# A change to a kernel

A Trainium2 kernel in Tile. Each change is traced through the code before it is run; then its result is given, and at the end why.

## The reference

~~~python
import jax, jax.numpy as jnp
from jax import lax
import numpy as np
D_MODEL = 1024
BATCH = 1
SEQ = 1024
DEPTH = 1
N_META = 16
CHUNK = 64
META_PAD = (-N_META) % CHUNK
DN_HEADS = 8
DN_DK = 128
DN_DV = 128
DN_QK = DN_HEADS * DN_DK
DN_VW = DN_HEADS * DN_DV
DN_CONV = 5
SC_WIDTH = 1024
SC_CONV = 3
D_FF = -(-8 * D_MODEL // (3 * 256)) * 256
RMS_EPS = 1e-6
L2_EPS = 1e-6
SPLIT_SIZES = [DN_QK, DN_QK, DN_VW, DN_VW, 2 * DN_HEADS, 2 * DN_HEADS,
               SC_WIDTH, SC_WIDTH, SC_WIDTH, D_MODEL, D_MODEL]
W_IN_COLS = sum(SPLIT_SIZES)
SPLIT_POINTS = list(np.cumsum(SPLIT_SIZES)[:-1].tolist())
kernel_name = "hybrid_deltanet_shortconv_encoder"
def rmsnorm(x, w):
    xf = x.astype(jnp.float32)
    y = xf * lax.rsqrt(jnp.mean(xf * xf, axis=-1, keepdims=True) + RMS_EPS)
    return (y * w.astype(jnp.float32)).astype(x.dtype)
def l2norm(t):
    return t * lax.rsqrt(jnp.sum(t * t, axis=-1, keepdims=True) + L2_EPS)
def depthwise_conv_centred(x, w):
    K, C = w.shape
    r = K // 2
    return lax.conv_general_dilated(
        x, w[:, None, :].astype(x.dtype), window_strides=(1,), padding=[(r, r)],
        dimension_numbers=("NWC", "WIO", "NWC"), feature_group_count=C)
def chunk_gated_delta_rule(q, k, v, g, beta):
    Bsz, T, H, dk = q.shape
    dv = v.shape[-1]
    N = T // CHUNK
    def chunks(t):
        return t.reshape(Bsz, N, CHUNK, H, t.shape[-1]).transpose(0, 1, 3, 2, 4)
    q, k, v = chunks(q), chunks(k), chunks(v)
    g = g.reshape(Bsz, N, CHUNK, H).transpose(0, 1, 3, 2)
    beta = beta.reshape(Bsz, N, CHUNK, H).transpose(0, 1, 3, 2)
    g = jnp.cumsum(g, axis=-1)
    tri = jnp.tril(jnp.ones((CHUNK, CHUNK), dtype=bool))
    strict = jnp.tril(jnp.ones((CHUNK, CHUNK), dtype=bool), -1)
    decay = jnp.exp(jnp.where(tri, g[..., :, None] - g[..., None, :], -jnp.inf))
    kk = jnp.einsum("bnhid,bnhjd->bnhij", k, k)
    lmat = jnp.where(strict, beta[..., :, None] * kk * decay, 0.0)
    a = lmat + jnp.eye(CHUNK, dtype=lmat.dtype)
    rhs = jnp.concatenate([v * beta[..., None], k * (beta * jnp.exp(g))[..., None]], axis=-1)
    sol = lax.linalg.triangular_solve(a, rhs, left_side=True, lower=True, unit_diagonal=True)
    u, w = sol[..., :dv], sol[..., dv:]
    qk = jnp.einsum("bnhid,bnhjd->bnhij", q, k) * decay
    q_dec = q * jnp.exp(g)[..., None]
    g_last = g[..., -1]
    k_dec = k * jnp.exp(g_last[..., None] - g)[..., None]
    xs = tuple(jnp.moveaxis(t, 1, 0) for t in (qk, q_dec, k_dec, u, w, jnp.exp(g_last)))
    def step(S, inp):
        qk_c, qd_c, kd_c, u_c, w_c, gl_c = inp
        v_new = u_c - jnp.einsum("bhcd,bhde->bhce", w_c, S)
        o_c = (jnp.einsum("bhcd,bhde->bhce", qd_c, S)
               + jnp.einsum("bhij,bhje->bhie", qk_c, v_new))
        S = S * gl_c[..., None, None] + jnp.einsum("bhcd,bhce->bhde", kd_c, v_new)
        return S, o_c
    S0 = jnp.zeros((Bsz, H, dk, dv), jnp.float32)
    _, o = lax.scan(step, S0, xs)
    return o.transpose(1, 0, 3, 2, 4).reshape(Bsz, T, H, dv)
def gated_deltanet_bidir(q, k, v, z, b_raw, a_raw, conv_w, A_log, dt_bias, norm_w):
    Bsz, L, _ = q.shape
    f32 = jnp.float32
    qkv = jax.nn.silu(depthwise_conv_centred(jnp.concatenate([q, k, v], axis=-1), conv_w)).astype(f32)
    qc, kc, vc = jnp.split(qkv, [DN_QK, 2 * DN_QK], axis=-1)
    qc = l2norm(qc.reshape(Bsz, L, DN_HEADS, DN_DK)) * (DN_DK ** -0.5)
    kc = l2norm(kc.reshape(Bsz, L, DN_HEADS, DN_DK))
    vc = vc.reshape(Bsz, L, DN_HEADS, DN_DV)
    beta = jax.nn.sigmoid(b_raw.astype(f32)).reshape(Bsz, L, 2, DN_HEADS)
    g = -jnp.exp(A_log.astype(f32)) * jax.nn.softplus(
        a_raw.astype(f32).reshape(Bsz, L, 2, DN_HEADS) + dt_bias.astype(f32))
    def pad(t):
        return jnp.pad(t, [(0, 0), (META_PAD, 0)] + [(0, 0)] * (t.ndim - 2))
    qp, kp, vp, bp, gp = pad(qc), pad(kc), pad(vc), pad(beta), pad(g)
    o_fwd = chunk_gated_delta_rule(qp, kp, vp, gp[:, :, 0], bp[:, :, 0])
    def flip(t):
        return jnp.flip(t, axis=1)
    o_bwd = flip(chunk_gated_delta_rule(flip(qp), flip(kp), flip(vp), flip(gp[:, :, 1]), flip(bp[:, :, 1])))
    o = (o_fwd + o_bwd)[:, META_PAD:]
    o = o * lax.rsqrt(jnp.mean(o * o, axis=-1, keepdims=True) + RMS_EPS) * norm_w.astype(f32)
    o = o * jax.nn.silu(z.reshape(Bsz, L, DN_HEADS, DN_DV).astype(f32))
    return o.reshape(Bsz, L, DN_VW).astype(z.dtype)
def setup_inputs(seed: int = 0) -> dict:
    key = jax.random.key(seed)
    ks = jax.random.split(key, 20)
    f32 = jnp.float32
    def nrm(k, shape, scale):
        return jax.random.normal(k, shape, f32) * scale
    x = jax.random.normal(ks[0], (BATCH, SEQ, D_MODEL), f32)
    meta_tokens = nrm(ks[1], (N_META, D_MODEL), 1.0)
    norm1_w = 1.0 + nrm(ks[2], (DEPTH, D_MODEL), 0.02)
    w_in = nrm(ks[3], (DEPTH, D_MODEL, W_IN_COLS), D_MODEL ** -0.5)
    dn_conv_w = nrm(ks[4], (DEPTH, DN_CONV, DN_QK * 2 + DN_VW), DN_CONV ** -0.5)
    A_log = jnp.log(jax.random.uniform(ks[5], (DEPTH, 2, DN_HEADS), f32, 1.0, 16.0))
    dt = jnp.exp(jax.random.uniform(ks[6], (DEPTH, 2, DN_HEADS), f32, np.log(1e-3), np.log(1e-1)))
    dt_bias = dt + jnp.log(-jnp.expm1(-dt))
    dn_norm_w = 1.0 + nrm(ks[7], (DEPTH, DN_DV), 0.02)
    sc_conv_w = nrm(ks[8], (DEPTH, SC_CONV, SC_WIDTH), SC_CONV ** -0.5)
    w_branch_dn = nrm(ks[9], (DEPTH, DN_VW, D_MODEL), DN_VW ** -0.5)
    w_branch_sc = nrm(ks[10], (DEPTH, SC_WIDTH, D_MODEL), SC_WIDTH ** -0.5)
    w_out = nrm(ks[11], (DEPTH, D_MODEL, D_MODEL), D_MODEL ** -0.5)
    norm2_w = 1.0 + nrm(ks[12], (DEPTH, D_MODEL), 0.02)
    w_gate_up = nrm(ks[13], (DEPTH, D_MODEL, 2 * D_FF), D_MODEL ** -0.5)
    w_down = nrm(ks[14], (DEPTH, D_FF, D_MODEL), D_FF ** -0.5)
    final_norm_w = 1.0 + nrm(ks[15], (D_MODEL,), 0.02)
    return {"x": x, "meta_tokens": meta_tokens, "norm1_w": norm1_w, "w_in": w_in,
            "dn_conv_w": dn_conv_w, "A_log": A_log, "dt_bias": dt_bias, "dn_norm_w": dn_norm_w,
            "sc_conv_w": sc_conv_w, "w_branch_dn": w_branch_dn, "w_branch_sc": w_branch_sc,
            "w_out": w_out, "norm2_w": norm2_w, "w_gate_up": w_gate_up, "w_down": w_down,
            "final_norm_w": final_norm_w}
def reference(x, meta_tokens, norm1_w, w_in, dn_conv_w, A_log, dt_bias, dn_norm_w,
              sc_conv_w, w_branch_dn, w_branch_sc, w_out, norm2_w, w_gate_up, w_down,
              final_norm_w):
    Bsz = x.shape[0]
    meta = jnp.broadcast_to(meta_tokens[None].astype(x.dtype), (Bsz, N_META, x.shape[-1]))
    h_res = jnp.concatenate([meta, x], axis=1)
    for l in range(DEPTH):
        h = rmsnorm(h_res, norm1_w[l])
        proj = h @ w_in[l]
        (q, k, v, z, b_raw, a_raw, sc_b, sc_c, sc_x, gate_a, gate_b) = jnp.split(proj, SPLIT_POINTS, axis=-1)
        o_dn = gated_deltanet_bidir(q, k, v, z, b_raw, a_raw, dn_conv_w[l], A_log[l], dt_bias[l], dn_norm_w[l])
        y_a = o_dn @ w_branch_dn[l]
        y_b = (sc_b * depthwise_conv_centred(sc_c * sc_x, sc_conv_w[l])) @ w_branch_sc[l]
        merged = jax.nn.sigmoid(gate_a) * y_a + jax.nn.sigmoid(gate_b) * y_b
        h_res = h_res + merged @ w_out[l]
        h2 = rmsnorm(h_res, norm2_w[l])
        gu = h2 @ w_gate_up[l]
        h_res = h_res + (jax.nn.silu(gu[..., :D_FF]) * gu[..., D_FF:]) @ w_down[l]
    out = rmsnorm(h_res, final_norm_w)
    return out[:, N_META:]
_drawn_inputs = setup_inputs
def setup_inputs(seed=0):
    import zlib
    import numpy as np
    out = dict(_drawn_inputs(seed))
    spreads = {}
    factors = {'meta_tokens': 3.73,
     'norm1_w': 2.724,
     'dn_norm_w': 29.639,
     'norm2_w': 13.373,
     'final_norm_w': 8.189}
    for name, (base, spread) in spreads.items():
        noise = np.random.default_rng([zlib.crc32(name.encode()), seed]).standard_normal(out[name].shape)
        drawn = base * np.exp(spread * noise) if base else spread * noise
        out[name] = __import__('jax').numpy.asarray(drawn.astype(out[name].dtype))
    for name, factor in factors.items():
        out[name] = (out[name] * factor).astype(out[name].dtype)
    return out
~~~

## The kernel

This version passes the check below. Parts that the changes do not touch are left out, as marked.

~~~python
from contextlib import ExitStack
import concourse.bass as bass
import concourse.tile as tile
from concourse import mybir
from concourse.masks import make_identity
from concourse._compat import with_exitstack
F32 = mybir.dt.float32
F32R = mybir.dt.float32r
I32 = mybir.dt.int32
AF = mybir.ActivationFunctionType
ALU = mybir.AluOpType
PSUM = bass.MemoryType.PSUM
DRAM = bass.MemoryType.DRAM
P = 128
D = 1024
KT = 8
SEQ = 1024
META = 16
L = SEQ + META
C0 = 48
LP = C0 + L
H = 8
NC = 8
# ... lines 24 to 27 left out
OQ, OK, OV, OZ, OBA, OSB, OSC, OSX, OGA, OGB = (
    0, 1024, 2048, 3072, 4096, 4128, 5152, 6176, 7200, 8224)
class Clock:
    def __init__(self):
        self.T = {e: 0.0 for e in ("pe", "dve", "act", "pool", "sp")}
        self.end = dict(self.T)
        self.seen, self.tags, self.free = {}, {}, {}
        self.table, self.ring, self.stalls = 0, 0.0, 0.0
    def region(self, ap):
        t, a = ap.tensor, ap.ap
        key = t.name
        if key not in self.seen:
# ... lines 40 to 51 left out
        p, lo = divmod(ap.offset, a[0][0])
        return key, p, p + a[0][1], lo, lo + 1 + sum(s * (n - 1) for s, n in a[1:])
    def known(self, ap, write=False, e=None):
        key, p0, p1, lo, hi = self.region(ap)
        t = self.free.get(key, 0.0) if write else 0.0
        for r in self.seen[key]:
            if r[0] < p1 and p0 < r[1] and r[2] < hi and lo < r[3]:
                t = max(t, 0.0 if e == "pe" == r[6] else r[4], r[5] if write or ap.space == PSUM and e != r[6] else 0.0)
        return t
    def note(self, ap, write, end, e):
        key, p0, p1, lo, hi = self.region(ap)
# ... lines 63 to 117 left out
    def did(self, e, op, a, kw):
        aps = [x for x in a if hasattr(x, "tensor") and hasattr(x, "ap")]
# ... lines 120 to 125 left out
        ready = max([self.known(x, False, e) for x in ins] + [self.known(x, True, e) for x in outs])
        if e == "sp":
# ... lines 128 to 144 left out
            end = land + 100
        else:
# ... lines 147 to 157 left out
            end = start + took
        self.end[e] = end
# ... lines 160 to 165 left out
        self.engine, self.name, self.clock = engine, name, clock
# ... lines 167 to 178 left out
def encoder_layer(ctx: ExitStack, tc: tile.TileContext, x, meta, norm1_w, w_in,
                  dn_conv_w, A_log, dt_bias, dn_norm_w, sc_conv_w, w_bdn, w_bsc,
                  w_out, norm2_w, w_gu, w_down, final_w, out):
    clock = Clock()
    nc = Engines(tc.nc, clock)
    x, out = x[0], out[0]
    w_in, w_bdn, w_bsc, w_out, w_gu, w_down = (
# ... lines 186 to 188 left out
    wp = ctx.enter_context(tc.tile_pool(name="wp", bufs=2))
    ap_ = ctx.enter_context(tc.tile_pool(name="ap", bufs=1))
    ps = ctx.enter_context(tc.tile_pool(name="ps", bufs=3, space=PSUM))
    dr = ctx.enter_context(tc.tile_pool(name="dr", bufs=1, space=DRAM))
    cnt = {"n": 0}
    def uid(s):
        cnt["n"] += 1
        return f"{s}_{cnt['n']}"
    def s4(n=1024):
        return tp.tile([P, 1024], F32, tag="s4", name=uid("s4"), bufs=4)[:, :n]
# ... lines 199 to 205 left out
        lock["bank"] = ps.tile([P, 512], F32, tag="v", name=uid("pv"), bufs=1)
        return lock["bank"]
    rot = {"i": 0, "later": False}
    def psany():
        rot["i"] += 1
        return (psm, psm, psm, psd, psd, pss, pss, psv)[rot["i"] % 8]()
# ... lines 212 to 214 left out
    def transpose(dst, src, n=P):
        nc.tensor.transpose(dst, src, ident[:n, :n])
    def split(hi, lo, src):
        nc.scalar.copy(hi, src)
        nc.vector.tensor_tensor(out=lo, in0=src, in1=hi.bitcast(F32), op=ALU.subtract)
# ... lines 220 to 223 left out
        return pool.tile(shape, F32, tag=tag, name=uid("raw"), bufs=1)
# ... lines 225 to 228 left out
    def wload(src, c0, n=P):
        wh, wl, raw = staged([P, KT, P])
# ... lines 231 to 233 left out
    def wrows(src, r0):
        wh, wl, raw = staged([P, KT * P])
# ... lines 236 to 238 left out
    def dense(po, w, xx, t0, n, m=P):
        wh, wl = w
        xh, xl = xx
        for k in range(KT):
            xhk, xlk = xh[k], xl[k]
            mm(po[:m, :n], wh[:, k, :m], xhk[:, t0:t0 + n], start=(k == 0), stop=False)
            mm(po[:m, :n], wh[:, k, :m], xlk[:, t0:t0 + n], start=False, stop=False)
            mm(po[:m, :n], wl[:, k, :m], xhk[:, t0:t0 + n], start=False, stop=(k == KT - 1))
    minus_half = keep.tile([P, 9], F32, name="minus_half")
    nc.gpsimd.memset(minus_half, -0.5)
    def rsqrt(y, a, plus=None):
# ... lines 250 to 259 left out
    def sub(out, a, b):
        nc.vector.tensor_tensor(out=out, in0=a, in1=b, op=ALU.subtract)
    def norm_T(t, rs, hn):
# ... lines 263 to 281 left out
        b22, t1, t2, t3 = (m[:, :, c] for m in m32)
# ... lines 283 to 287 left out
    def turn_T2(c):
        b21h, b21l = (m[:, :, c].bitcast(F32) for m in mov["B21"])
        t2 = m32[2][:, :, c]
        sub(t2, b21h, t2)
        nc.vector.tensor_tensor(out=t2, in0=t2, in1=b21l, op=ALU.add)
    p_d = [dr.tile([P, SEQ], F32, name=f"p_d{i}") for i in range(KT)]
    yc_d = [dr.tile([P, SEQ], F32, name=f"yc_d{i}") for i in range(KT)]
    ta_d = [dr.tile([P, SEQ], F32, name=f"ta_d{i}") for i in range(KT)]
    tb_d = [dr.tile([P, SEQ], F32, name=f"tb_d{i}") for i in range(KT)]
    z_d = [dr.tile([P, SEQ], F32, name=f"z_d{i}") for i in range(H)]
    o_d = [dr.tile([P, SEQ], F32, name=f"o_d{i}") for i in range(KT)]
    xn_d = [dr.tile([P, D], F32, name=f"xn_d{i}") for i in range(KT)]
    cols = keep.tile([P, 25], F32, name="cols")
    def low(shape, dtype=F32R):
        return [ap_.tile([P, n, *shape], dtype, tag=f"al{i}", name=uid("al")) for i, n in enumerate((4, 2, 2))]
    def eighths(tiles):
        return [t[:, i] for t in tiles for i in range(t.shape[1])]
    low_tiles = low([LP])
    high_tiles = [ap_.tile([P, 4, LP], F32R, tag=f"ah{i}", name=f"hTh{i}") for i in range(2)]
    hx = eighths(high_tiles), eighths(low_tiles)
    ph1 = ctx.enter_context(ExitStack())
    c1 = ph1.enter_context(tc.tile_pool(name="c1", bufs=1))
    d1 = ph1.enter_context(tc.tile_pool(name="d1", bufs=1))
    HALF = ((0, 520), (520, 520))
    QCH = ((0, 336), (336, 320), (656, 384))
    QUERY = ((14, 322), *QCH[1:])
# ... lines 314 to 320 stand in the diff
        return on("dve")
# ... lines 322 to 328 stand in the diff
        def step(self):
            t0 = T["dve"]
            r = next(self.gen, "end")
            if r == "end":
                self.done = True
            else:
                self.ready = r
            return T["dve"] - max(t0, T["pe"])
    lanes = {"conv": [], "short": [], "fs": [], "norm": []}
    spent = {"conv": 0.0, "short": 0.0, "fs": 0.0, "norm": 0.0}
    def enqueue(lane, gen):
        j = Job(gen)
        if not lanes[lane]:
            spent[lane] = max(spent[lane], min(spent.values()))
        lanes[lane].append(j)
        return j
    def force(job):
        lock["forced"] = True
        for q in lanes.values():
            if job in q:
                while not job.done:
                    while not q[0].done:
                        q[0].step()
                    q.pop(0)
        lock["forced"] = False
    WEIGHT = {"conv": 1.0, "short": 1.0, "fs": 4.0, "norm": 0.1}
    rest = []
    t_h = {n: dr.tile([P, 4, 512], F32, name=f"sum_{n}") for n in ("T1", "T2", "T3", "T4")}
    def block_sums():
        a, b = (d1.tile([P, 2, L], F32, tag="kq", name=uid("tt"), bufs=3).rearrange("p a t -> p (a t)")[:, :2048]
                .rearrange("p (k t) -> p k t", k=4) for _ in range(2))
        first = slice(C0 + META, C0 + META + 512)
        second = slice(C0 + META + 512, C0 + META + 1024)
# ... lines 362 to 403 left out
    def dense_steps(po, w, xx, t0, n, sweep=False):
# ... lines 405 to 408 left out
        if sweep:
            order.sort(key=lambda e: e[1])
        for i, (k, j) in enumerate(order):
# ... lines 412 to 417 left out
    def later(t, f):
        late.append((t, f))
        if not rot["later"]:
            run_late(True)
    def run_late(flush=False):
        while late and (flush or late[0][0] <= T["pe"]):
            late.pop(0)[1]()
    raws = []
    def row_buffer():
        if len(raws) >= 3:
            force(raws[-3])
        return d1.tile([P, 1044], F32, tag="ra", name=uid("ra"), bufs=3)
    held_halves = set()
    next_half = [0]
    def free_halves():
# ... lines 433 to 439 stand in the diff
        if hold:
            held_halves.add(i)
            return t, i
        return t
    def conv_job(raw, dst, col, st_, first):
        for h0, hn in ((first, 520 - first), HALF[1]):
            acc = dst[:, h0:h0 + hn]
            while st_["rows"] < h0 + hn + 4:
                yield max(T["pe"], T["dve"]) + 300
            yield after(raw[:, h0:h0 + hn + 4], acc)
            for t in (0, 1, 3, 4):
                nc.vector.scalar_tensor_tensor(out=acc, in0=raw[:, h0 + t:h0 + t + hn], scalar=wc[:, t, col:col + 1],
# ... lines 452 to 459 left out
    def u_qkv(h, i, w):
        st_ = heads[h]
        col = (8 + h, h, 16 + h)[i]
        raw = None
        sub = {"rows": 0}
        for ci, (t0, n) in enumerate(QUERY if i == 1 else QCH):
            po = psm()
            yield from dense_steps(po, w, hx, t0, n, sweep=(h == i == ci == 0))
            if raw is None:
# ... lines 469 to 474 left out
                dst = (st_["kq"][:, 0], st_["kq"][:, 1], st_["vT"])[i]
                raw = row_buffer()
# ... lines 477 to 479 left out
            def evict(raw=raw, dst=dst, po=po, t0=t0, n=n, ci=ci):
# ... lines 481 to 484 left out
            if ci == 1:
                job = enqueue("conv", conv_job(raw, dst, col, sub, META if i == 1 else 0))
                raws.append(job)
        key = ("tk", "tq", "tv")[i]
        def watch():
            return job.done
        st_[key] = watch
    def short_job(cx, j):
        for i in range(2):
            while not free_halves():
                yield T["pe"] + 200
            yc, held = half_buffer(True)
# ... lines 497 to 505 left out
            nc.sync.dma_start(yc_d[j][:, 512 * i:512 * i + 512], yc[:, :512])
            held_halves.discard(held)
    def u_short(j, i, w):
        st_ = shorts[j]
        if i < 2:
            for t0, n in ((14, 322), (336, 320), (656, 384)):
                po = psm()
                yield from dense_steps(po, w, hx, t0, n)
                if "cx" not in st_:
                    st_["cx"] = row_buffer()
                    nc.gpsimd.memset(st_["cx"][:, 1026:1028], 0.0)
                    raws.append(Job(iter(())))
                sl = st_["cx"][:, t0 - 14:t0 - 14 + n]
                def evict(sl=sl, po=po, n=n):
                    if i == 0:
                        nc.scalar.copy(sl, po[:, :n])
                    else:
                        nc.vector.tensor_tensor(out=sl, in0=po[:, :n], in1=sl, op=ALU.mult)
                later(pe(), evict)
            if i == 1:
                run_late(True)
                st_["job"] = enqueue("short", short_job(st_["cx"], j))
                raws[st_["ri"]] = st_["job"]
# ... lines 529 to 535 stand in the diff
                    T["pe"] += 100
                    yield
                yc, held = half_buffer(True)
                nc.sync.dma_start(yc, yc_d[j][:, 512 * i2:512 * i2 + 512])
                po = psm()
                yield from dense_steps(po, w, hx, META + 512 * i2, 512)
                def evict(yc=yc, held=held, po=po, i2=i2):
                    nc.vector.tensor_tensor(out=yc, in0=po, in1=yc, op=ALU.mult)
                    nc.sync.dma_start(p_d[j][:, 512 * i2:512 * i2 + 512], yc)
                    held_halves.discard(held)
                later(pe(), evict)
    def u_z(h, w):
        for i in range(2):
            po = psm()
            yield from dense_steps(po, w, hx, META + 512 * i, 512)
            def evict(po=po, i=i):
# ... lines 552 to 555 left out
            later(pe(), evict)
    def cs(c):
        return slice(META + c * P, META + (c + 1) * P)
    B = lambda b: slice(32 * b, 32 * b + 32)
# ... lines 560 to 614 left out
    def g_norm(h, st_):
# ... lines 616 to 624 left out
        def square(src, dst, p=P):
# ... lines 626 to 628 left out
        def tok(c2):
# ... lines 630 to 639 left out
        nxt = tok(0)
# ... lines 641 to 649 left out
        for c2 in range(4):
            pt, t = nxt
            if c2 < 3:
                nxt = tok(c2 + 1)
# ... lines 654 to 683 left out
        ready = lambda c: (c, 0) in st_["exp"] and (c, 1) in st_["exp"]
# ... lines 685 to 722 left out
    def g_inv(h, st_):
        NP = st_["NP"]
        yield from take("inv")
        E = psv().rearrange("p (d c i) -> p d c i", d=2, c=NC)
# ... lines 727 to 745 left out
        job = enqueue("fs", fs_job(h, fN, fP))
        while not job.done:
            yield T["pe"] + 100
        XT = dn.tile([P, 2, 512], F32, tag="fN", name=uid("XT"))
# ... lines 750 to 759 left out
        pairs = ((0, 0, 1), (0, 2, 3), (1, 1, 0), (1, 3, 2))
        T2 = dn.tile([P, NC, 32], F32, tag="T2", name=uid("T2"))
# ... lines 762 to 793 left out
        lo, hi = slice(0, 64), slice(64, 128)
        T3 = XT[:, 0].rearrange("p (c i) -> p c i", c=NC)
# ... lines 796 to 831 left out
    def g_scan(h, st_):
# ... lines 833 to 841 left out
        O = st_["O"] = dn.tile([P, NC, P], F32, tag="o", name=uid("o"), bufs=2)
        oacc = [O[:, c] for c in range(NC)]
        bank = newbank()
# ... lines 845 to 856 left out
        for i in range(NC):
# ... lines 858 to 861 left out
            b1 = newbank()
# ... lines 863 to 877 left out
            b2 = newbank()
# ... lines 879 to 898 left out
            t2 = pe()
# ... lines 900 to 915 left out
            for d in range(2):
                c = cd[d]
                eg = eG[:, c, hd[d]:hd[d] + 1]
                first = c not in seen
# ... lines 920 to 937 left out
    def g_out(h, st_):
# ... lines 939 to 950 left out
        job = enqueue("norm", norm())
# ... lines 952 to 954 left out
        while not heads[h].get("z"):
            yield T["pe"] + 300
        for c4 in range(2):
            oT = O[:, 4 * c4:4 * c4 + 4]
# ... lines 959 to 961 left out
            yield clock.known(z_, True)
            nc.sync.dma_start(z_, z_d[h][:, c4 * 512:(c4 + 1) * 512])
            for c in range(4):
                nc.scalar.activation(oacc[4 * c4 + c], oacc[4 * c4 + c], AF.Copy, scale=y[:, 4 * c4 + c:4 * c4 + c + 1])
                t = A()
            scaled_heads += c4
# ... lines 968 to 970 left out
            for c in range(4):
                transpose(pt[:, c], oacc[4 * c4 + c])
            yield max(pe(), after(z_))
            nc.vector.scalar_tensor_tensor(out=oT, in0=pt, scalar=cols[:, 24:25], in1=z_.rearrange("p (c t) -> p c t", c=4),
                                           op0=ALU.mult, op1=ALU.mult)
# ... lines 976 to 982 stand in the diff
    qkv_units = [(off + h * P, lambda w, h=h, i=i: u_qkv(h, i, w), h, i)
# ... lines 984 to 992 stand in the diff
    def qkv_ok():
        h, i = qkv_units[0][2:]
        return h < near + 3 and (i < 2 or h < nscan + 2)
    def pick():
        mid = fill_units and fill_units[0][3] == 1
        if qkv_units and qkv_ok() and not (mid and qkv_units[0][3] == 2):
            u = qkv_units.pop(0)
        elif fill_units:
            u = fill_units.pop(0)
# ... lines 1002 to 1008 stand in the diff
        if not must and clock.known(u[1][0][:, k] if i % 2 else u[2]) > max(T["pe"], T[("act", "dve")[i % 2]]):
            return
        u[3][0] = i + 1
        if i % 2:
            nc.vector.tensor_tensor(out=u[1][1][:, k], in0=u[2][:, k], in1=u[1][0][:, k].bitcast(F32), op=ALU.subtract)
            V()
        else:
            nc.scalar.copy(u[1][0][:, k], u[2][:, k])
            A()
    def start_streams():
        nonlocal ndec, nnorm, nmeta, ninv, nvals, nscan, nout
        h = ndec
        if h < H and h < freed + 3 and not decs and (h < 2 or "steps" in heads[h - 2]):
            decs.append([g_decay(h, heads[h]), T["dve"] + HOP, h])
            ndec += 1
        h = nnorm
        if h < H and ndec and h < scaled_heads + 3 and not norms and all(k in heads[h] and heads[h][k]() for k in ("tk", "tq")):
            norms.append([g_norm(h, heads[h]), T["dve"] + HOP, h])
            nnorm += 1
        h = nmeta
        if h < H and not metas and heads[h].get("Nm_done") and (h < 2 or "steps" in heads[h - 2]):
            metas.append([g_meta(h, heads[h]), T["dve"] + HOP, h])
# ... lines 1031 to 1069 left out
    with tc.tile_pool(name="st", bufs=1) as st:
# ... lines 1071 to 1077 left out
        rows = st.tile([P, 2, P], F32, name="rows")
# ... lines 1079 to 1113 left out
        def highs(t):
            for g in range(2):
                bank, h_, _, p = part(t, g)
                nc.scalar.copy(h_, bank[:, :, :p])
        def lows(t, g):
            bank, h_, cols_, p = part(t, g)
# ... lines 1120 to 1231 left out
        for _ in gen0:
# ... lines 1233 to 1238 left out
        for _ in gen1:
# ... lines 1240 to 1244 left out
    def g_gates():
# ... lines 1246 to 1302 left out
        for d in range(2):
# ... lines 1304 to 1316 left out
            pr = psd()
# ... lines 1318 to 1335 left out
    dn = ph1.enter_context(tc.tile_pool(name="dn", bufs=1))
# ... lines 1337 to 1353 left out
        nc.gpsimd.tensor_scalar(out=U2[d][h0:h0 + 64], in0=U[d][h0:h0 + 64], scalar1=-1.0, scalar2=None, op0=ALU.add)
        nc.gpsimd.tensor_copy(U2[d][oth:oth + 64], U[d][oth:oth + 64])
        nc.gpsimd.tensor_scalar(out=mask2[:, d], in0=U[d], scalar1=-1.0, scalar2=-NEG, op0=ALU.add, op1=ALU.mult)
    meta_inv = [dn.tile([P, P], F32, name=f"meta_inv{i}") for i in range(2)]
    for m_ in meta_inv:
        nc.gpsimd.memset(m_, 0.0)
# ... lines 1360 to 1370 stand in the diff
            pump()
            T["pe"] += 100
            ahead.append(pick())
            continue
        for k in range(u[3][0], 4):
            split_part(u, k)
# ... lines 1377 to 1382 stand in the diff
                split_part(ahead[0], ahead[0][3][0], False)
            run_streams()
            pump()
    run_late(True)
# ... lines 1387 to 1394 stand in the diff
        return tp.tile(shape, dtype, tag=tag, name=uid(tag))
    mg = [None, None]
    lo, hi = slice(0, 512), slice(512, 1024)
    halves = (lo, hi)
    add = lambda out, a, b: nc.vector.tensor_tensor(out=out, in0=a, in1=b, op=ALU.add)
    slots = {"b0": tp, "b1": tp, "b2": tp, "b3": tp, "mB": tp, "mA": tp, "al0": ap_, "ah0": ap_, "ah1": ap_}
    def pair(tag):
        return slots[tag].tile([P, 4, D], F32, tag=tag, name=uid("pair"))
    def block(dst, w, r, c):
        nc.sync.dma_start(dst, w[512 * c:512 * c + 512, halves[r]].rearrange("(k p) n -> p k n", p=P))
    def by_two(f, out, a, b):
        for k in (slice(0, 2), slice(2, 4)):
            f(out[:, k], a[:, k], b[:, k])
    ring = [(tp, ("raw0", "raw1")), (wp, ("wh", "wl")), (wp, ("raw0", "raw1")), (wp, ("wh", "wl"))]
# ... lines 1409 to 1424 stand in the diff
            if n == 7:
                if then:
                    ready.append(halved(then[0]["A"], 0, then[1]))
# ... lines 1428 to 1434 stand in the diff
            for f in between[n][0]:
                f()
# ... lines 1437 to 1443 stand in the diff
                        mm(bank[t], a[:, c], b, start=fresh, stop=first and k == 3 and j == 2,
                           skip_group_check=not first)
                split_next(n, k)
                for f in between[n][1 + k]:
# ... lines 1448 to 1454 stand in the diff
                elif n == 2:
                    u2s = keep_
                else:
                    p5s = keep_
            elif n == 6:
                evict(1, tok[0], bank, None)
            else:
                evict(*((0, tok[0], bank, p1s), (1, tok[1], bank, p5s), (0, tok[1], bank, u2s))[(1, 4, 5).index(n)])
    def p_block(dst, kh, half):
        for k in range(4):
# ... lines 1465 to 1497 stand in the diff
    def states(r, half):
        c = slice(C0 + META + 512 * half, C0 + META + 512 * half + 512)
        return lambda k: tuple(x[4 * r + k][:, c] for x in hx)
    def pieces(n=4):
        return [t[:, halves[i]] for t in (s4() for _ in range(n // 2)) for i in range(2)]
    def evict_gate(dst):
        def evict(r, half, bank, plus):
            for t in range(4):
                if plus is None:
                    if t % 2 == 0:
                        two = pieces(2)
                    x_ = two[t % 2]
                    nc.scalar.activation(x_, bank[t], AF.Tanh, scale=0.5)
                else:
                    x_ = plus[t]
                    add(x_, bank[t], x_)
# ... lines 1514 to 1546 stand in the diff
        block(PG[:, :, lo], w_bsc, 1, 1)
    def gate_half(src, j, half, ths):
        if j % 2 == 0:
            ths.append(s4())
        th = ths[-1][:, halves[j % 2]]
        nc.sync.dma_start(th, src[j][:, halves[half]])
        return th
    def evict_sc(r, half, bank, plus):
        ths = []
        for t in range(4):
            th = gate_half(tb_d, 4 * r + t, half, ths)
            if mg[r] is None:
                mg[r] = big(("mA", "mB")[r], [P, 4, SEQ], F32)
            x_ = bank[t]
            if plus is not None:
                x_ = plus[t]
                add(x_, bank[t], x_)
            nc.vector.scalar_tensor_tensor(out=mg[r][:, t, halves[half]], in0=th, scalar=1.0, in1=x_,
                                           op0=ALU.add, op1=ALU.mult)
    def evict_dn(r, half, bank, plus):
        ths = []
        for t in range(4):
            th = gate_half(ta_d, 4 * r + t, half, ths)
            x_ = bank[t]
            if plus is not None:
                x_ = plus[t]
                add(x_, bank[t], x_)
            nc.vector.scalar_tensor_tensor(out=th, in0=th, scalar=1.0, in1=x_, op0=ALU.add, op1=ALU.mult)
            m_ = mg[r][:, t, halves[half]]
            add(m_, m_, th)
    def o_block(key, kh, half):
        for k in range(4):
            nc.sync.dma_start(dn_[key][:, k, hi], o_d[4 * kh + k][:, halves[half]])
    w_part = lambda key, r, c: block(dn_[key][:, :, lo], w_bdn, r, c)
    none = [[], [], [], [], []]
    during_sc = [
        [[sc_late], [], [], [], []],
        [[lambda: (new(dn_, "A", "b0"), w_part("A", 0, 0), o_block("A", 0, 1))],
         [lambda: by_two(sub, L_(sc, "F"), L_(sc, "B"), L_(sc, "C"))], [],
         [lambda: by_two(sub, R_(sc, "G"), R_(sc, "B"), R_(sc, "C"))], []],
        [[lambda: (new(dn_, "F", "al0"), o_block("F", 1, 0))],
         [lambda: (new(dn_, "E", "b1"), w_part("E", 1, 0), o_block("E", 0, 0))], [], [], []],
        [[lambda: (new(dn_, "C", "b3"), w_part("C", 1, 1))], [lambda: by_two(sub, L_(dn_, "E"), L_(dn_, "A"), L_(dn_, "E"))], [],
         [lambda: by_two(sub, R_(dn_, "E"), R_(dn_, "F"), R_(dn_, "E"))], []],
        [[], [lambda: by_two(add, R_(dn_, "C"), R_(dn_, "E"), R_(dn_, "A"))], [],
# ... lines 1592 to 1598 stand in the diff
    def wo_row(j):
        raw = s4(D)
        nc.sync.dma_start(raw, w_out[j * P:j * P + P, :])
        split(*(t[:, j % 4] for t in wo[j // 4]), raw)
    out_tiles = []
    def out_tile():
        t = len(out_tiles)
        mh, ml = wtiles([P, KT, P])
        for i in range(2):
            split(mh[:, 4 * i:4 * i + 4], ml[:, 4 * i:4 * i + 4], mg[i][:, :, t * P:(t + 1) * P])
        out_tiles.append((mh, ml))
    during_dn = [
        [[lambda: (new(dn_, "G", "ah1"), w_part("G", 1, 1))], [lambda: by_two(add, L_(dn_, "D"), L_(dn_, "C"), L_(dn_, "A"))], [],
         [lambda: by_two(sub, R_(dn_, "D"), R_(dn_, "F"), R_(dn_, "C"))], []],
        [[], [lambda: by_two(sub, L_(dn_, "F"), L_(dn_, "B"), L_(dn_, "C"))], [],
         [lambda: by_two(sub, R_(dn_, "G"), R_(dn_, "B"), R_(dn_, "C"))], []],
        none,
        [[lambda: wo_tiles(0, ("b0", "b3"))], [lambda: wo_row(0)], [lambda: wo_row(1)], [lambda: wo_row(2)], []],
# ... lines 1617 to 1625 stand in the diff
    mov = {n: (b_hl[i][:, 0], b_hl[i][:, 1]) for i, n in enumerate(("B11", "B21"))}
    m_ = low([2, 512], F32)
    m32 = [m_[0][:, 0:2], m_[0][:, 2:4], m_[1], m_[2]]
    m32 = [m.rearrange("p k i c -> p (k i) c") for m in m32]
    for t in range(KT):
        if t:
            out_tile()
        mh, ml = out_tiles[t]
        xr = s4(D)
        nc.sync.dma_start(xr, x[t * P:(t + 1) * P])
        for n in range(2):
            po = psany()
            sl = slice(512 * n, 512 * n + 512)
# ... lines 1639 to 1644 left out
        hn = s4(D)
        last = t == KT - 1
        if last:
# ... lines 1648 to 1662 left out
        spare.extend(rawtile([P, KT, P]) for _ in range(0 if j else 2))
# ... lines 1664 to 1694 left out
        po = psany()
        product(po, A_["A11"], "B11")
        nc.scalar.copy(p1, po)
        po = psany()
# ... lines 1699 to 1721 left out
    def load_raw(a, b, k):
        raw = rawtile([P, D])
# ... lines 1724 to 1726 left out
    def operands(a, b, k):
        nonlocal step, rings, early
        if step < 2:
            h_, l_ = wtiles([P, D])
        elif step < 4:
            if early is None:
                early = big("mB", [P, 4, D])
            h_, l_ = (early[:, 2 * (step - 2) + i] for i in range(2))
        else:
            if rings is None:
                rings = eighths([ap_.tile([P, 4, D], F32R, tag=f"ah{i}", name=f"ring_h{i}") for i in range(2)]), eighths(low([D]))
            h_, l_ = (r[step % 8] for r in rings)
# ... lines 1739 to 1763 left out
    p1_2 = [tp.tile([P, 512], F32, tag="t2", name=uid("t2"), bufs=2) for _ in range(2)]
# ... lines 1765 to 1788 left out
            a11, a21 = (tp.tile([P, 512], F32, tag="t2", name=uid("t2"), bufs=2) for _ in range(2))
# ... lines 1790 to 1821 left out
    rows = [s4(D) for _ in range(4)] + [rows2[:, t] for t in range(4)]
# ... lines 1823 to 1827 left out
    def tile_step(bank, hl, t, first, last):
        h_, l_ = hl
# ... lines 1830 to 1857 left out
    def half_step(hl, i, first, last):
        h_, l_ = hl
        c, qh = slice(3 * P, 4 * P), slice(512 + 256 * i, 768 + 256 * i)
        po = (bank_x[3], bank_y[3])[i][:, quarters[i]]
# ... lines 1862 to 1880 left out
    for n, (a, b, bank) in enumerate((("A11", "B11", bank_x), ("A12", "B21", bank_y), ("S2", "T2", bank_x), ("S1", "T1", bank_y),
                                      ("S3", "T3", bank_x), ("S4", "B22", bank_y), ("A22", "T4", bank_x))):
# ... lines 1883 to 1919 left out
def kernel(**inputs):
# ... lines 1921 to 1926 left out
    for name in _INS:
        a = _np.ascontiguousarray(inputs[name])
        arrays[f"in_{name}_dram"] = a
        args.append(nc.dram_tensor(f"in_{name}_dram", a.shape, mybir.dt.from_np(a.dtype), kind="ExternalInput").ap())
    args.append(nc.dram_tensor("out_0_dram", (1, SEQ, D), F32, kind="ExternalOutput").ap())
# ... lines 1932 to 1935 left out
~~~

## The check

Each version is built for the chip and then run in the instruction-level simulator with its race detector on. The run must end, and the outputs must be finite and agree with the reference within bounds. A version can fail by a data race, a semaphore race, a deadlock, NaN or inf, wrong values, a read of memory that it has not written, or a refusal by the build. The simulator fills memory that was never written with NaN and refuses most reads of bytes that still belong to an earlier tile. Tile gives a tile its slot at its first write; tiles of one tag take their slots in the order in which the code first writes them, while other ready work may be reordered; a deadlock over slots is found when the kernel is built. The race detector takes semaphore waits and drains, with what follows from them, as order. Queue order serves between TensorE's matmuls and transposes, except in the row-tile case below; on another engine it does not order a compute instruction's write after an earlier compute instruction's read, whatever the distance. It also counts as data races, when nothing orders them, two engines on one PSUM bank and 32-partition quadrant, reads included; two matmuls from different row tiles of one tiling mode into one bank and quadrant; and two Pool instructions in which different Q7 cores both read or both write the same 16 partitions, the cores being counted from each operand's start partition. A wait on an engine's compute instruction covers its earlier compute instructions. Most reads of SBUF or PSUM bytes last written under another tensor's name are refused, padding included.

## Change 1, to the kernel above

~~~diff
--- before.py
+++ after.py
@@ -314,7 +314,7 @@
     HOP, DEP = 150, 127
     T = clock.T
     def on(e):
-        return clock.end[e] + 495
+        return clock.end[e] + 445
     def pe():
         return clock.end["pe"] + 25
     def V():
@@ -322,7 +322,7 @@
     def A():
         return on("act")
     def after(*aps):
-        return max(clock.known(x) for x in aps) + 495
+        return max(clock.known(x) for x in aps) + 445
     class Job:
         def __init__(self, gen):
             self.gen, self.ready, self.done, self.spent = gen, T["pe"], False, 0.0
@@ -433,7 +433,7 @@
         return [i for i in (next_half[0], 1 - next_half[0]) if i not in held_halves]
     def half_buffer(hold=False):
         if not free_halves():
-            force(shorts[-1]["job"])
+            force(next(s["job"] for s in shorts[6::-1] if "job" in s))
         i = free_halves()[0]
         next_half[0] = 1 - i
         t = d1.tile([P, 512], F32, tag=f"rb{i}", name=uid("rb"), bufs=1)
@@ -529,7 +529,7 @@
             else:
                 st_["ri"] = len(raws) - 1
         else:
-            force(shorts[-1]["job"])
+            force(st_["job"])
             run_late(True)
             for i2 in range(2):
                 while not free_halves():
@@ -976,7 +976,8 @@
             t = V()
             held_halves.discard(held)
             lock["scan"] = None
-            nc.sync.dma_start(o_d[h][:, c4 * 512:(c4 + 1) * 512].rearrange("p (c t) -> p c t", c=4), oT)
+            queue = nc.sync if h < H - 1 else tc.nc.scalar
+            queue.dma_start(o_d[h][:, c4 * 512:(c4 + 1) * 512].rearrange("p (c t) -> p c t", c=4), oT)
             yield t
     heads = [dict() for _ in range(H)]
     shorts = [dict() for _ in range(8)]
@@ -984,9 +985,11 @@
                  for h in range(H) for i, off in enumerate((OK, OQ, OV))]
     fill_units = [(OZ + h * P, lambda w, h=h: u_z(h, w), None, None) for h in range(H)]
     fill_units += [(off + j * P, lambda w, j=j, i=i: u_short(j, i, w), None, i)
-                   for j in range(8) for i, off in enumerate((OSC, OSX))]
-    fill_units += [(OSB + j * P, lambda w, j=j: u_short(j, 2, w), None, None) for j in range(7)]
-    fill_units.append((OSB + 7 * P, None, None, None))
+                   for j in (3, 7, 0, 1, 2, 4, 5, 6) for i, off in enumerate((OSC, OSX))]
+    for at, j in ((-4, 7), (-8, 3)):
+        fill_units.insert(at, (OSB + j * P, lambda w, j=j: u_short(j, 2, w), None, None))
+    fill_units += [(i, None, None, None) for i in range(4)]
+    second = []
     NEAR = 1
     done = freed = near = scaled_heads = 0
     decs, norms, metas, invs, vals, scans, outs = [], [], [], [], [], [], []
@@ -1002,7 +1005,14 @@
         else:
             return None
         raw = rawtile([P, KT, P])
-        nc.sync.dma_start(raw, w_in[:, u[0]:u[0] + P].rearrange("(k p) c -> p k c", p=P))
+        if u[1] is None:
+            rows = raw.rearrange("p (r c) n -> p r (c n)", r=2)
+            nc.sync.dma_start(rows, w_in[2 * P * u[0]:2 * P * (u[0] + 1), OGB:OGB + 512].rearrange("(r p) n -> p r n", p=P))
+            if u[0] > 1:
+                second.extend(rows[:, r] for r in range(2))
+                return None
+        else:
+            nc.sync.dma_start(raw, w_in[:, u[0]:u[0] + P].rearrange("(k p) c -> p k c", p=P))
         return [u, None, raw, [0]]
     def split_part(u, i, must=True):
         k = slice(4 * (i // 2), 4 * (i // 2) + 4)
@@ -1360,11 +1370,9 @@
     SPL = 4
     rot["later"] = True
     decs.append([g_gates(), T["pe"], None])
-    cover = None
+    ready = []
     while done < H or qkv_units or fill_units or any(ahead):
         u = ahead.pop(0)
-        if u and u[0][1] is None:
-            cover, u = u, None
         if u is None:
             run_late()
             run_streams()
@@ -1377,6 +1385,9 @@
         if ahead[0]:
             ahead[0][1] = wtiles([P, KT, P])
         ahead.append(pick())
+        if u[0][1] is None:
+            ready.extend(tuple(t.rearrange("p (r c) n -> p r (c n)", r=2)[:, r] for t in u[1]) for r in range(2))
+            continue
         for n_, _ in enumerate(u[0][1](u[1])):
             run_late()
             if ahead[0] and n_ >= SPL and ahead[0][3][0] < 4 and n_ % 2 == 0:
@@ -1387,8 +1398,6 @@
     for g in rest:
         for _ in g:
             pass
-    for k in range(cover[3][0], 4):
-        split_part(cover, k)
     ph1.close()
     tp = ctx.enter_context(tc.tile_pool(name="tp", bufs=1))
     def big(tag, shape, dtype=F32R):
@@ -1409,16 +1418,15 @@
     steps_done = 0
     def halved(pr, k, n):
         nonlocal steps_done
-        pool, tags = ring[steps_done % 4]
+        pool, tags = ring[(1, 1, 0, 1)[steps_done] if steps_done < 4 else (2, 0, 1, 3)[steps_done % 4]]
         steps_done += 1
         h_, l_ = (pool.tile([P, D], F32R, tag=g, name=uid(g), bufs=2 if g[0] == "w" else 1) for g in tags)
-        split(h_[:, :n], l_[:, :n], pr[:, k, :n])
+        split(h_[:, :n], l_[:, :n], pr[k] if isinstance(pr, list) else pr[:, k, :n])
         return h_, l_
     def snap(n):
         keep_ = ap_.tile([P, 4, 512], F32, tag=("al1", None, "al2", "al1")[n], name=uid("snap"))
         return [keep_[:, t] for t in range(4)]
-    ready = []
-    def seven(pairs, X, Y, tok, evict, between, moving={}, snap=snap, last_first=False, then=None):
+    def seven(pairs, X, Y, tok, evict, between, moving={}, snap=snap, last_first=False, then=None, tiles=4):
         p1s = u2s = p5s = None
         def split_next(n, k):
             n, k = n + (k == 3), (k + 1) % 4
@@ -1428,7 +1436,7 @@
                 return
             key = "ABCDEFG"[n]
             if not ready:
-                ready.extend(halved(pairs[key], q, 512 if key in moving else D)
+                ready.extend(halved(pairs.get(key + '_', pairs[key]), q, 512 if key in moving else D)
                              for q in (range(4) if last_first and n == 6 else (k,)))
         for n, (key, bank, first) in enumerate((("A", X, True), ("B", Y, True), ("C", X, False), ("D", Y, True),
                                                 ("E", X, False), ("F", Y, False), ("G", X, False))):
@@ -1437,7 +1445,7 @@
             for k in range(4):
                 h_, l_ = ready.pop(0) if ready else halved(pairs[key], k, 512 if key in moving else D)
                 bh, bl = moving[key](k) if key in moving else (h_[:, hi], l_[:, hi])
-                for t in range(4):
+                for t in range(tiles):
                     c = slice(t * P, t * P + P)
                     for j, (a, b) in enumerate(((h_, bh), (h_, bl), (l_, bh))):
                         fresh = first and k == j == 0
@@ -1448,7 +1456,7 @@
                     f()
             if n in (0, 2, 3):
                 keep_ = snap(n)
-                for t in range(4):
+                for t in range(tiles):
                     nc.scalar.copy(keep_[t], bank[t])
                 if n == 0:
                     p1s = keep_
@@ -1465,33 +1473,27 @@
             nc.sync.dma_start(dst[:, k], p_d[4 * kh + k][:, halves[half]])
     L_ = lambda d, key: d[key][:, :, lo]
     R_ = lambda d, key: d[key][:, :, hi]
-    w_gate = {"a": w_in[:, OGA:OGA + D], "b": w_in[:, OGB:OGB + D]}
+    w_gate = [w_in[:, o:o + D] for o in (OGB, OSB, OGA)]
     gb = {k: pair(t) for k, t in zip("ABCDEG", ("b0", "b1", "b2", "b3", "mB", "mA"))}
     gb["F"] = gb["B"]
-    ga, sc, dn_ = {}, {}, {}
+    gs, ga, sc, dn_ = {}, {}, {}, {}
     def t_block(d, key, n):
         nc.sync.dma_start(R_(d, key), t_h[n])
     def g_block(d, key, r, c):
-        block(L_(d, key), w_gate["b" if d is gb else "a"], r, c)
+        block(L_(d, key), w_gate[0 if d is gb else 1 if d is gs else 2], r, c)
     def new(d, key, tag):
         d[key] = pair(tag)
-    front = [
-        lambda: (g_block(gb, "A", 0, 0), g_block(gb, "E", 1, 0)),
-        lambda: (g_block(gb, "C", 1, 1), g_block(gb, "B", 0, 1), t_block(gb, "C", "T2")),
-        lambda: (by_two(sub, L_(gb, "E"), L_(gb, "A"), L_(gb, "E")), t_block(gb, "D", "T1"), t_block(gb, "E", "T3")),
-        lambda: (by_two(sub, L_(gb, "C"), L_(gb, "C"), L_(gb, "E")), by_two(add, L_(gb, "D"), L_(gb, "C"), L_(gb, "A")),
-                 g_block(gb, "G", 1, 1), t_block(gb, "G", "T4"))]
-    front.pop(0)()
-    yc = s4(SEQ)
-    nc.sync.dma_start(yc, yc_d[7])
-    for i in range(2):
-        po = psany()
-        dense(po, cover[1], hx, C0 + META + 512 * i, 512)
-        nc.vector.tensor_tensor(out=yc[:, halves[i]], in0=po, in1=yc[:, halves[i]], op=ALU.mult)
-        front.pop(0)()
-    nc.sync.dma_start(p_d[7], yc)
-    for f in front:
-        f()
+    for half in range(2):
+        for key, r in (("A", 0), ("E", 1), ("C", 1)):
+            rows = slice(512 * (key == "C") + 256 * half, 512 * (key == "C") + 256 * half + 256)
+            nc.sync.dma_start(gb[key][:, 2 * half:2 * half + 2, lo], w_gate[0][rows, halves[r]].rearrange("(k p) n -> p k n", p=P))
+        nc.sync.dma_start(gb["C"][:, 2 * half:2 * half + 2, hi], t_h["T2"][:, 2 * half:2 * half + 2])
+    t_block(gb, "D", "T1")
+    t_block(gb, "E", "T3")
+    g_block(gb, "G", 1, 1)
+    t_block(gb, "G", "T4")
+    g_block(gb, "B", 0, 1)
+    gb["B_"] = second
     raw_slots.extend((tp, f"raw{i}") for i in range(2))
     bank_m = [psm(), psm(), psm(), psd()]
     bank_d = [psd(), pss(), pss(), psv()]
@@ -1514,33 +1516,54 @@
                     nc.scalar.activation(x_, x_, AF.Tanh, scale=0.5)
                 nc.sync.dma_start(dst[4 * r + t][:, halves[half]], x_)
         return evict
-    during_gb = [
-        [[], [], [], [], []],
-        [[lambda: (new(ga, "A", "b0"), g_block(ga, "A", 0, 0))], [], [], [], []],
-        [[], [lambda: by_two(sub, L_(gb, "F"), L_(gb, "B"), L_(gb, "C"))], [], [], []],
-        [[lambda: (new(ga, "E", "b2"), g_block(ga, "E", 1, 0), t_block(ga, "E", "T3"))], [], [], [], []],
-        [[lambda: (new(ga, "C", "b3"), g_block(ga, "C", 1, 1), t_block(ga, "C", "T2"))], [],
-         [lambda: by_two(sub, L_(ga, "E"), L_(ga, "A"), L_(ga, "E"))], [], []],
-        [[lambda: (new(ga, "D", "mB"), t_block(ga, "D", "T1"))], [], [],
-         [lambda: by_two(sub, L_(ga, "C"), L_(ga, "C"), L_(ga, "E"))], []],
-        [[lambda: (new(ga, "B", "b1"), g_block(ga, "B", 0, 1), ga.update(F=ga["B"]))], [],
-         [lambda: by_two(add, L_(ga, "D"), L_(ga, "C"), L_(ga, "A"))], [], []]]
+    def evict_sb(r, half, bank, plus):
+        for t in range(3):
+            y_ = tp.tile([P, 512], F32, tag="t2", name=uid("t2"), bufs=2)
+            nc.sync.dma_start(y_, yc_d[4 * r + t][:, halves[half]])
+            if plus is None:
+                x_ = y_
+                nc.vector.tensor_tensor(out=x_, in0=bank[t], in1=y_, op=ALU.mult)
+            else:
+                x_ = plus[t]
+                add(x_, bank[t], x_)
+                nc.vector.tensor_tensor(out=x_, in0=x_, in1=y_, op=ALU.mult)
+            nc.sync.dma_start(p_d[4 * r + t][:, halves[half]], x_)
+    def sums_of(d):
+        return (lambda: by_two(sub, L_(d, "F"), L_(d, "B"), L_(d, "C")), lambda: by_two(sub, L_(d, "E"), L_(d, "A"), L_(d, "E")),
+                lambda: by_two(sub, L_(d, "C"), L_(d, "C"), L_(d, "E")), lambda: by_two(add, L_(d, "D"), L_(d, "C"), L_(d, "A")))
+    def during(d, nxt):
+        f_f, f_e, f_c, f_d = sums_of(d)
+        half = lambda i: [lambda: sub(L_(d, "E")[:, 2 * i:2 * i + 2], L_(d, "A")[:, 2 * i:2 * i + 2], L_(d, "E")[:, 2 * i:2 * i + 2])]
+        then_c = lambda i: [lambda: sub(L_(d, "C")[:, 2 * i:2 * i + 2], L_(d, "C")[:, 2 * i:2 * i + 2], L_(d, "E")[:, 2 * i:2 * i + 2])]
+        n_f, n_e, n_c, n_d = sums_of(nxt)
+        new_a = [lambda: (new(nxt, "A", "b0"), g_block(nxt, "A", 0, 0))]
+        new_e = [lambda: (new(nxt, "E", "b2"), g_block(nxt, "E", 1, 0), t_block(nxt, "E", "T3"))]
+        first = d is gb
+        last = [] if first else [lambda: (new(d, "G", "mA"), g_block(d, "G", 1, 1), t_block(d, "G", "T4"))]
+        return [
+            [last, [], [], [], []],
+            [[], [], half(0), then_c(0), []] if first else [[], [f_d], [], [], []],
+            [[], half(1) + then_c(1), [f_d], [], []] if first else [new_a, [f_f], [], [], []],
+            [new_a + new_e if first else new_e, [], [], [], []],
+            [[lambda: (new(nxt, "C", "b3"), g_block(nxt, "C", 1, 1), t_block(nxt, "C", "T2"))], [f_f] if first else [], [n_e], [], []],
+            [[lambda: (new(nxt, "D", "mB"), t_block(nxt, "D", "T1"))], [], [], [n_c], []],
+            [[lambda: (new(nxt, "B", "b1"), g_block(nxt, "B", 0, 1), nxt.update(F=nxt["B"]))], [], [], [], []]]
+    f_e, f_c, f_d = sums_of(sc)[1:]
     during_ga = [
         [[lambda: (new(ga, "G", "mA"), g_block(ga, "G", 1, 1), t_block(ga, "G", "T4"))], [], [], [], []],
-        [[lambda: (new(sc, "A", "b0"), block(L_(sc, "A"), w_bsc, 0, 0), p_block(R_(sc, "A"), 0, 0))], [], [], [], []],
-        [[], [lambda: by_two(sub, L_(ga, "F"), L_(ga, "B"), L_(ga, "C"))], [], [], []],
+        [[], [sums_of(ga)[3]], [], [], []],
+        [[lambda: (new(sc, "A", "b0"), block(L_(sc, "A"), w_bsc, 0, 0), p_block(R_(sc, "A"), 0, 0))], [sums_of(ga)[0]], [], [], []],
         [[lambda: (new(sc, "E", "b2"), block(L_(sc, "E"), w_bsc, 1, 0), p_block(R_(sc, "E"), 0, 1))], [], [], [], []],
-        [[lambda: (new(sc, "C", "b3"), block(L_(sc, "C"), w_bsc, 1, 1), p_block(R_(sc, "C"), 1, 1))], [],
-         [lambda: by_two(sub, L_(sc, "E"), L_(sc, "A"), L_(sc, "E"))], [], []],
+        [[lambda: (new(sc, "C", "b3"), block(L_(sc, "C"), w_bsc, 1, 1), p_block(R_(sc, "C"), 1, 1))], [], [f_e], [], []],
         [[lambda: new(sc, "D", "mB")], [lambda: by_two(sub, R_(sc, "D"), R_(sc, "E"), R_(sc, "A"))],
-         [lambda: by_two(sub, R_(sc, "E"), R_(sc, "C"), R_(sc, "E"))],
-         [lambda: by_two(sub, L_(sc, "C"), L_(sc, "C"), L_(sc, "E"))], []],
+         [lambda: by_two(sub, R_(sc, "E"), R_(sc, "C"), R_(sc, "E"))], [f_c], []],
         [[lambda: (new(sc, "B", "b1"), block(L_(sc, "B"), w_bsc, 0, 1), p_block(R_(sc, "B"), 1, 0))],
-         [lambda: by_two(add, R_(sc, "C"), R_(sc, "E"), R_(sc, "A"))],
-         [lambda: by_two(add, L_(sc, "D"), L_(sc, "C"), L_(sc, "A"))], [], []]]
-    for d, X, Y, dst, during, then in ((gb, bank_m, bank_d, tb_d, during_gb, (ga, 512)), (ga, bank_d, bank_m, ta_d, during_ga, (sc, D))):
-        seven(d, X, Y, (0, 1), evict_gate(dst), during, {"A": states(0, 0), "B": states(1, 0), "F": states(1, 1)},
-              lambda n: pieces(), then=then)
+         [lambda: by_two(add, R_(sc, "C"), R_(sc, "E"), R_(sc, "A"))], [f_d], [], []]]
+    gate_moving = {"A": states(0, 0), "B": states(1, 0), "F": states(1, 1)}
+    for d, X, Y, ev, hooks, then, n in ((gb, bank_m, bank_d, evict_gate(tb_d), during(gb, gs), (gs, 512), 4),
+                                        (gs, bank_d, bank_m, evict_sb, during(gs, ga), (ga, 512), 3),
+                                        (ga, bank_m, bank_d, evict_gate(ta_d), during_ga, (sc, D), 4)):
+        seven(d, X, Y, (0, 1), ev, hooks, gate_moving, lambda n: pieces(), then=then, tiles=n)
     def sc_late():
         PF, PG = sc["F"], sc["G"] = pair("ah0"), pair("ah1")
         p_block(PF[:, :, hi], 1, 1)
@@ -1592,7 +1615,7 @@
          [lambda: by_two(sub, L_(dn_, "C"), L_(dn_, "C"), L_(dn_, "E"))], []],
         [[lambda: (new(dn_, "B", "b2"), w_part("B", 0, 1), o_block("B", 1, 1))], [], [], [], []],
         [[lambda: new(dn_, "D", "ah0")], [], [], [], []]]
-    seven(sc, bank_m, bank_d, (0, 1), evict_sc, during_sc, then=(dn_, D))
+    seven(sc, bank_d, bank_m, (0, 1), evict_sc, during_sc, then=(dn_, D))
     wo = {}
     def wo_tiles(g, tags):
         wo[g] = [big(t, [P, 4, D]) for t in tags]
@@ -1617,9 +1640,9 @@
         [[], [lambda: wo_row(3)], [lambda: wo_tiles(1, ("b2", "b1"))], [lambda: wo_row(4)], []],
         none,
         [[out_tile, lambda: wo_row(5)], [], [lambda: wo_row(6)], [lambda: wo_row(7)], []]]
-    seven(dn_, bank_d, bank_m, (1, 0), evict_dn, during_dn, last_first=True)
+    seven(dn_, bank_m, bank_d, (1, 0), evict_dn, during_dn, last_first=True)
     woh, wol = ([wo[j // 4][i][:, j % 4] for j in range(KT)] for i in range(2))
-    rot["i"] = 7
+    rot["i"] = 4
     wrow = big("w2", [P, D], F32)
     nc.sync.dma_start(wrow, norm2_w[0:1, :].broadcast_to([P, D]))
     b_hl = [ap_.tile([P, 2, 4, 512], F32R, tag=f"ah{i}", name=f"b_hl{i}") for i in range(2)]
~~~

### Trace

1. Hunks in order.
- `on`/`after` 495→445: host-side clock constants, which change emission order.
- `half_buffer`: `force` targets the first job found in `shorts[6::-1]`; tags `rb0`/`rb1`.
- `u_short` with i=2: forces its own `st_["job"]`; reads `yc_d[j]`.
- `g_out`: head 7's `o_d` stores are issued from the ACT queue.
- `fill_units`: short order 3,7,0,1,2,4,5,6; OSB units only for j=3 and 7; four None units; new list `second`.
- `pick`: None units DMA OGB rows into a `rawtile`.
- Main loop: `cover` removed; `ready` filled from `wtiles`.
- `halved`: new ring order (wp `wh`/`wl`, tp and wp `raw0`/`raw1`); accepts a list operand.
- `seven`: `tiles` argument and `key + '_'` lookup.
- Front loads of `gb` rewritten; `gb["B_"] = second`.
- `evict_sb`, `sums_of`, `during`: a third pass `gs` with 3 tiles, tag `t2`, `yc_d`, `p_d`.
- X and Y banks swapped for `sc` and `dn_`; `rot["i"] = 4`.

2. Fill order. `insert(-4, j=7)` puts OSB7 before the four units of j=5,6. `insert(-8, j=3)` then sees the tail 2C, 2X, 4C, 4X, OSB7, 5C, 5X, 6C, 6X; index -8 is 2X, so OSB3 falls between 2C and 2X. Jobs 3 and 7 exist by then, so `st_["job"]` resolves.
- `st_["ri"] = len(raws) - 1` is taken at the end of 2C. OSB units call no `row_buffer`, and a qkv unit between 2C and 2X only appends after that index, so `ri` stays valid.
- `mid` reads the head of the list, which is now OSB3, so a v unit can come between 2C and 2X. One `row_buffer` per unit with `bufs=3` would need three intervening units to reach the `cx` slot of j=2. `qkv_ok` depends on the clock, so this is possible but not shown.
- `shorts[6::-1]` skips j=7. `StopIteration` would need both halves held before job 3 exists, and the other holders are in left-out lines.

3. None units. Unit i loads rows 256i..256i+255 and columns OGB..OGB+511. The view `p (r c) n -> p r (c n)` is [128, 2, 512], matching the source.
- Units 0 and 1 are returned, receive `wtiles`, and have their splits finished by the `for k in range(u[3][0], 4)` loop before the new `continue`. `ready` then holds k=0..3 of block (r=0, c=0), the A weights.
- Units 2 and 3 go to `second` as rows 512..1023, equal to `g_block(gb,"B",0,1)`.
- `rawtile` appears to rotate two slots (`raw0`, `raw1`, `bufs=1`; lines 220 to 223 are left out). Unit 0's split is finished when it is popped, then unit 2 is picked; unit 1 is split, then unit 3 is picked. Each slot is taken after its last reader is emitted.
- The loop stays alive through `fill_units or any(ahead)`, and later `pick` calls return None without a tile.

4. The ring while `ready` holds both `wh`/`wl` slots (two tiles, `bufs=2`). `split_next` splits only `if not ready`. With four entries, that first happens after n=0, k=3 is popped and its matmuls are emitted.
- Step 0 (B0): ring[1], freed by the A k=0,1 tile.
- Step 1 (B1): ring[1], the second slot.
- Step 2 (B2): ring[0], tp `raw0`/`raw1`. `raw_slots.extend` only registers the names.
- Step 3 (B3): ring[1], B0's slot, whose matmuls are already emitted.
- Step 4 (C0): ring[2], wp `raw0`/`raw1`, which hold `second`. All four reads of `second` were emitted in steps 0 to 3, so the release precedes it and no cycle forms.
- Steady order 2,0,1,3: the two w uses alternate over two slots.
- `split(h_[:, :512], ..., pr[k])` has [128,512] on both sides, ACT then DVE, all SBUF.

5. Winograd sums for `gb`. Pairs are A=(r0,c0), E=(r1,c0), C=(r1,c1), loaded by k-halves; the `rows` slice gives 0/256 for A and E and 512/768 for C. Assuming `between[n][1+k]` runs after `split_next(n,k)`:
- n=1, k=1: E[0:2]=A−E. n=1, k=2: C[0:2]=C−E. C0 is split at n=1, k=3, after both.
- C1 is split at n=2, k=0, from half 0. Then `half(1) + then_c(1)` run in slot 1, ahead of the C2 split at k=1.
- `f_d` (D=C+A) sits in slot 2 of n=2, after both C halves; D0 is split at k=3. D's R half comes from `t_block(gb,"D","T1")`.
- `f_f` (F=B−C in place on `gb["B"]`) runs at n=4 slot 1. It sits in the same row as `new(nxt,"C","b3")` in slot 0, which takes the tag of `gb["C"]`.

6. Does that row form a cycle? The emission order at n=4 is: DMA into the new b3 tile (queue SP), then `f_f` reading the old `gb["C"]` (DVE). The tag has one buffer, so the new tile's first write waits for the release of old C, which needs `f_f`.
- `f_f` needs `gb["B"]` and `gb["C"]`, both loaded long before, and nothing from the new tile.
- `L_(d,"C")` with d=gb still names the old tile.
- Allocation happens at the first write and other ready work may be reordered, so the DMA is deferred until `f_f` completes.
- `n_e` in slot 2 reads nxt A (b0) and E (b2), created at n=3. Old b0 was last read by `f_d` at n=2. b2 holds `gb["D"]` by the zip order ABCDEG to b0, b1, b2, b3, mB, mA.

7. Correction to steps 5 and 6: the zip gives C=b2, D=b3, E=mB, G=mA.
- `new(nxt,"C","b3")` at n=4 replaces `gb["D"]`, fully split by n=3, k=2. That closes.
- `new_e` at n=3 slot 0 takes b2, the tag of `gb["C"]`, which `f_f` still reads at n=4 slot 1. In the old order `f_f` ran at n=2, before b2 was retaken.
- The gs E DMAs must therefore wait for `f_f`, emitted a full row later.
- `f_f` depends only on the B load, the C sums, and no PE work, because B's splits read `second`. It is ready early.
- What is emitted between them on SP: the n=4 slot 0 loads (b3), and no eviction stores, since the n=3 step is a snap on ACT. No DVE work before `f_f` needs the deferred E tile. Even in strict queue order, DVE reaches `f_f` without the blocked SP entries: the n=1 eviction stores precede them, and `pieces()` at n=3 wait only on those earlier stores. No cycle results.

8. `gs` and `ga` tags: A=b0, E=b2, C=b3, D=mB, B=F=b1, G=mA.
- For d=gs, `new_e` at n=3 takes b2 = `gs["E"]`, whose splits run from n=3, k=3 to n=4, k=2. This pattern deserves a test: the splits do not need the new tile, and the n=4 eviction's `yc_d` loads queue behind the DMA but are consumed after those splits. The same holds for D on mB against `gb["E"]`, done by n=5. It resolves without a cycle.
- `f_d` at n=1 precedes `new_a` at n=2, which precedes `f_f`. `f_f` follows the last B split (n=1, k=2) and precedes b3's reuse at n=4.

9. `tiles=3`.
- Column tiles 0 to 2 of each 512 half give j=0,1,2 and 4,5,6; j=3 and 7 come from phase 1. All eight `p_d` are written.
- `gs` token offset `C0 + META` matches the removed `dense`.
- The snap copies three of four pieces. The fourth shares an `s4` tile with the third, and is never read.
- The `p_d` r=0 half 0 write is at gs n=1; all writes precede the reads in `during_ga`.
- The `t2` tiles [128,512] with `bufs=2` match the later use of that tag in tp, so no growth.
- The banks alternate m/d, d/m, m/d, d/m, m/d. The unused fourth bank in `gs` keeps the same tile, and the next `start=fresh` clears it.

10. ACT-queue DMA: the Trainium skill's page "DMA: Bandwidth & Descriptors" states that a DMA issued from ACT is HWDGE like one from SP, so a plain fp32 store is legal. Tile tracks `oT` and `o_d` as before. `rot["i"] = 4` starts `psany` at index 5; all earlier banks have been read by then.

11. Weighing. No fault is certain from the printed lines. The riskiest access is the DMA into b2 for `gs["E"]` emitted before `f_f` reads `gb["C"]`. It is closed because `f_f` reads only old tiles and the slot is granted after their release. The next risks are the ring step onto wp `raw0`/`raw1` and the clock-dependent order in step 2. A slot deadlock is the likeliest alternative, and the forecast is a pass.

Verdict before the run: it passes the check (chance of passing: 66 in 100).

### Result

The version produced NaN or inf.

~~~text
NonfiniteError: yc_d6_91 has 65536 nan elements, 100%
~~~

## Trying a fix

The message names the DRAM tile `yc_d[6]`; 65536 is 128 × 512, one half read by `evict_sb` (r=1, t=2), wholly unwritten. Only `short_job` stores `yc_d`. Before, every OSB unit forced `shorts[-1]["job"]`, the last one queued, so all eight jobs ran. Change 1 queues 3,7,0,1,2,4,5,6, and `force(st_["job"])` covers only 3 and 7. The main loop's condition counts heads and units, not pending jobs, so job 6 can be dropped at `ph1.close()`. The repair must finish the short lane before that. Forcing job 6 after `run_late(True)` drains the FIFO, when late evictions have freed their halves. `half_buffer` has the same slip: `shorts[6::-1]` picks job 3 while 7, 0, 1 or 2 is pending; the lane's last job is the right one.

~~~diff
--- before.py
+++ after.py
@@ -434,5 +434,5 @@
     def half_buffer(hold=False):
         if not free_halves():
-            force(next(s["job"] for s in shorts[6::-1] if "job" in s))
+            force(lanes["short"][-1])
         i = free_halves()[0]
         next_half[0] = 1 - i
@@ -1396,4 +1396,5 @@
             pump()
     run_late(True)
+    force(shorts[6]["job"])
     for g in rest:
         for _ in g:
~~~

Every short job now stores both halves of its `yc_d` before the pool closes, and Tile orders those DRAM writes before the reads in `evict_sb`. No tile is added. A forced job could spin if both halves stayed held, but the scans are done and the late evictions flushed by then. The `half_buffer` edit matters only where halves run out. What remains is a second fault in the three-pass slot order that the NaN hid. Chance of passing: 83 in 100.

The patched version passed the check.

The run confirms that the short lane had been left unfinished; the patched version was not run on a chip. The added `force` cures the fault, emits the missing stores and gives up no part of the change. The `half_buffer` edit is not proven: both edits went into one run, no run tested it alone, and with an empty lane `lanes["short"][-1]` fails. "every OSB unit forced" is false: the one for j=7 was `(OSB + 7 * P, None, None, None)`, run as `cover` without a `force`.

## Why change 1 failed

The rule comes from the code: a job is a Python generator, and its instructions exist only as far as something steps it. `force` steps `q[0]` until its target is done, so forcing the job enqueued last drains the lane. That protected these lines before the change.

Now jobs 3 and 7 are the first two enqueued, and no short unit after job 6's own calls `row_buffer`. A chip would be harmed too (not run): the instructions are absent, so `p_d[6]` would be computed from unwritten DRAM.

The trace in hindsight. No step asked who writes `yc_d` before `evict_sb` reads it. Step 2 checked only that "Jobs 3 and 7 exist by then", not what the removed `force(shorts[-1]["job"])` had guaranteed for the other six. Step 8 touched "the n=4 eviction's `yc_d` loads" for deadlock only. Step 9 concluded "All eight `p_d` are written" and assumed their `yc_d` inputs were complete. Step 3 quoted part of the loop condition without noting that it omits `lanes`.

The printed code left the gap open: None units 0 and 1 `continue` before the unit loop that calls `pump()`. Units 2 and 3 come back from `pick` as None. Once `fill_units` and `qkv_units` are empty and `ahead` holds only None, the loop goes on only while `done < H`, so no further `pump()` is assured. The body of `pump` is left out; nothing printed shows that it finishes a job.

Steps 5 and 6 had the tags wrong, which step 7 corrected. The b2 reuse that step 11 ranked riskiest also stands in the patched version, which built without a deadlock and passed.

To carry over. When instructions are emitted by queued generators and a change moves their consumer or narrows a `force`, check for each job, above all the last one enqueued, which line steps it past the stores of its output before the code emits the read.
